# A change to a kernel

A Trainium2 kernel in raw Bass. Each change is traced through the code before it is run; then its result is given, and at the end why.

## The inputs

From the reference program:

~~~python
D_MODEL = 2048
BATCH = 1
SEQ = 256
DEPTH = 1
LRU_WIDTH = 2560
LRU_HEADS = 20
LRU_HEAD_DIM = LRU_WIDTH // LRU_HEADS
LRU_CONV = 4
LRU_CONV_LEFT = 2
LRU_C = 8.0
CONV_WIDTH = 2048
CONV_GROUPS = 16
SHORT_CONV = 3
SHORT_CONV_LEFT = 1
D_FF = 4 * D_MODEL
ALPHA = float((2 * DEPTH) ** 0.25)
BETA = float((8 * DEPTH) ** -0.25)
LN_EPS = 1e-5
SPLIT_SIZES = (LRU_WIDTH, CONV_WIDTH, CONV_WIDTH, CONV_WIDTH, D_MODEL, D_MODEL)
SPLIT_POINTS = tuple(int(v) for v in np.cumsum(SPLIT_SIZES)[:-1])
IN_COLS = int(sum(SPLIT_SIZES))
_first_inputs = first_inputs
_narrow_inputs = first_inputs
HEAD_DIM = 64
A_HEADS = 8
A_WIDTH = A_HEADS * HEAD_DIM
DILATED_PAIRS = ((128, 1), (512, 4), (2048, 16))
B_WIDTH = 512
CONV_WIDTH_2 = 31
C_Q_HEADS = 16
C_KV_HEADS = 2
C_WIDTH = C_Q_HEADS * HEAD_DIM
C_WINDOW = 128
MIX_WIDTH = A_WIDTH + B_WIDTH + C_WIDTH
IN_WIDTH = sum(IN_WIDTHS)
D_FF_2 = -(-(8 * D_MODEL) // (3 * 256)) * 256
BLOCK = 128
EPS = 1e-6
def setup_inputs(seed=0):
    out = dict(first_inputs(seed))
    for name, value in second_inputs(seed + 1).items():
        if name != "x":
            out[name + "_2"] = value
    return out
def setup_inputs(seed=0):
    import zlib
    import numpy as np
    out = dict(_drawn_inputs(seed))
    spreads = {}
    factors = {'mlp_b2': 8.0,
     'norm1_g_2': 8.0,
     'w_in_2': 8.0,
     'a_q_g_2': 8.0,
     'a_k_g_2': 8.0,
     'conv_w_2': 8.0,
     'conv_b_2': 200.0,
     'conv_ln_g_2': 200.0,
     'conv_ln_b_2': 200.0,
     'c_q_g_2': 8.0,
     'c_k_g_2': 8.0,
     'c_sinks_2': 21.434,
     'w_out_2': 8.0,
     'norm2_g_2': 8.0,
     'w_gate_2': 8.0,
     'w_up_2': 8.0,
     'w_down_2': 8.0}
    for name, (base, spread) in spreads.items():
        noise = np.random.default_rng([zlib.crc32(name.encode()), seed]).standard_normal(out[name].shape)
        drawn = base * np.exp(spread * noise) if base else spread * noise
        out[name] = __import__('jax').numpy.asarray(drawn.astype(out[name].dtype))
    for name, factor in factors.items():
        out[name] = (out[name] * factor).astype(out[name].dtype)
    return out
~~~

## The kernel

This version passes the check below. Parts that the changes do not touch are left out, as marked.

~~~python
from contextlib import ExitStack
import numpy as np
import concourse.bass as bass
from concourse import mybir
P = 128
S = 256
D = 2048
LRU_W, LRU_HEADS = 2560, 20
CONV_W = 2048
D_FF = 4 * D
D_FF2 = 5632
A_HEADS, C_HEADS, C_KV, HD = 8, 16, 2, 64
# ... lines 13 to 43 left out
class Steps:
# ... lines 45 to 50 left out
    def need(self, n=None):
        self.eng.wait_ge(self.sem, self.base + (self.n if n is None else n))
    def enter(self, i, per):
        self.before, self.per = self.base + self.n, per
# ... lines 55 to 60 left out
def ds(a, n):
    return slice(a, a + n) if isinstance(a, int) else bass.ds(a, n)
def build(nc, x_in, prm_in, const_in, w8, w10, out):
    with ExitStack() as ctx:
# ... lines 65 to 79 left out
        (series, _, b3), (hh,), (mx, x_res), (res, bconv, probs, probs_t, vt), (_, squares2) = in_turn(
# ... lines 81 to 85 left out
            [("res", [P, KT, S], F32),
             ("bconv", [P, 4, S], F32),
             ("probs", [P, 3, 2, 3 * P], F32),
             ("probs_t", [P, 2, 2, 3 * P], F32),
             ("vt", [P, 2, 5, P], F32)],
# ... lines 91 to 144 left out
        GA = ctx.enter_context(nc.psum_tensor("ps_a", [P, SN, 512], F32))
# ... lines 146 to 159 left out
        const_ready = sem("const_ready")
        exp_lam = sem("exp_lam")
        xx_hi, xx_lo = sem("xx_hi"), sem("xx_lo")
        u_made, u_hi, u_lo = sem("u_made"), sem("u_hi"), sem("u_lo")
        gate_out = sem("gate_out")
        a_ready, sq_ready = sem("a_ready"), sem("sq_ready")
        tanh_ready, one_minus, root_ready = sem("tanh_ready"), sem("one_minus"), sem("root_ready")
        h_sum, h_hi, h_lo = sem("h_sum"), sem("h_hi"), sem("h_lo")
        vg_made, vg_hi, vg_lo = sem("vg_made"), sem("vg_hi"), sem("vg_lo")
        merged, m_turned, m_kept, m_hi, m_lo = (sem(n) for n in ("merged", "m_turned", "m_kept", "m_hi", "m_lo"))
        z_half, z_kept, acc_out = sem("z_half"), sem("z_kept"), sem("acc_out")
        x_back, x_turned = [sem(f"x_back{s}") for s in range(SN)], sem("x_turned")
        seed_turned, seed_kept = sem("seed_turned"), sem("seed_kept")
        norm_var, norm_sd, norm_scale, norm_tok0, norm_tok1, norm_turned, norm_kept, norm_kept1 = (
            [sem(f"{k}{n}") for n in range(2)]
            for k in ("ln_var", "ln_sd", "ln_scale", "ln_tok0_", "ln_tok1_", "ln_turned", "ln_kept",
                      "ln_kept1_"))
        first_hi, first_lo = sem("first_hi"), sem("first_lo")
        first_turned, first_kept, first_kept1 = sem("first_turned"), sem("first_kept"), sem("first_kept1")
        ff_made, ff_hi, ff_lo, res_seed = sem("ff_made"), sem("ff_hi"), sem("ff_lo"), sem("res_seed")
        nsq, nvar, nsd = ([sem(f"{k}{n}") for n in range(4)] for k in ("norm_sq", "norm_var", "norm_sd"))
        bg_made, bg_sig, b_made = sem("bg_made"), sem("bg_sig"), sem("b_made")
        b_sum, b_mean, b_cent, b_sq, b_var, b_sd, b_norm, b_silu = (
            sem(n) for n in ("b_sum", "b_mean", "b_cent", "b_sq", "b_var", "b_sd", "b_norm", "b_silu"))
        tok_sum, tok_root, tok_ready = sem("tok_sum"), sem("tok_root"), sem("tok_ready")
        head_sq, head_var, head_sd, head_norm, head_turned, head_kept, v_kept = (
            sem(n) for n in ("head_sq", "head_var", "head_sd", "head_norm", "head_turned", "head_kept", "v_kept"))
        score_psum, score_out, peak_ready, exp_done = (
            sem(n) for n in ("score_psum", "score_out", "peak_ready", "exp_done"))
        p_scaled, pt_psum, pt_out, o_psum = (sem(n) for n in ("p_scaled", "pt_psum", "pt_out", "o_psum"))
        mix_hi, mix_lo = sem("mix_hi"), sem("mix_lo")
        sq_summed, b_part = sem("sq_summed"), sem("b_part")
        b_hi, b_lo = sem("b_hi"), sem("b_lo")
        rms_ready = sem("rms_ready")
        gate_sum, gate_act = sem("gate_sum"), sem("gate_act")
        tile_done, tile_out = sem("tile_done"), sem("tile_out")
        out_done = sem("out_done")
        XX_H1, XX_N1, XX_N2 = range(3)
        Q0 = 142
        HEADS_END = (4, 12, 20, 28, 36)
        V_END, MIX_AT = 44, 44
        PAIRS = [(cqt[:, t, :], ckt[:, 0, :], 4, 1) for t in range(8)] + [(aqt[:, t, :], akt[:, t, :], t, 0) for t in range(4)]
        PAIRS_AT, EVERY = 16, 3
        B_MEAN_AT, B_VAR_AT = 45, 48
        MIX_PIECES = ([(0, p) for p in range(4, 8)] + [(1, p) for p in range(4, 8)]
                      + [(s, p) for p in (0, 2, 3, 1) for s in range(2)])
        MIX_END = MIX_AT + len(MIX_PIECES)
        WO_BANKS = (GA[:, 0:2, :], GB[:, 2:4, :], GB[:, 0:2, :], GA[:, 2:4, :])
        W2_BANKS = (GB[:, 0:2, :], GB[:, 2:4, :], GA[:, 0:2, :], GA[:, 2:4, :])
        def normed_tile(b, j):
            return GA[:, 2 * (b % 2) + j % 2, (j // 2) * S:(j // 2) * S + S]
        def heads_of(x):
            return GB[:, 2:4, 0:P] if x == 0 else GB[:, 2 * (x % 2 == 0):2 * (x % 2 == 0) + 2, :]
        def mix_tile(k):
            return xx[:, k, :] if k < 8 else mixc[:, k - 8, :]
        def mixed(n):
            return mix_tile(n + 8 if n < 8 else n - 8)
        def pair_at(m, late):
# ... lines 218 to 225 stand in the diff
            def quad(q, src, at, width):
                for r in range(RING):
                    sp.wait_ge(lo_even if r % 2 == 0 else lo_odd, 2 * q - 1 + r // 2)
                    sp.dma_start(w_raw[:, r, 0:width], src[ds(at + r, 1), :, :].rearrange("a p n -> (a p) n")
                                 ).then_inc(raw_in[r], 16)
            for b in range(8):
                if b >= 4:
                    sp.wait_ge(lo_even if b % 2 == 0 else lo_odd, 1 + (b - 4) // 2)
                sp.dma_start(zz[:, 2 * b:2 * b + 2, :], x_in[:, 2 * b:2 * b + 2, :]).then_inc(x_loaded[b], 16)
                sp.dma_start(w_raw[:, b % 4, 0:N8], w8[b, :, :]).then_inc(raw_in[b % 4], 16)
            sp.dma_start(prm[:, :], prm_in).then_inc(params_in, 16)
            for k in range(2):
                quad(2 + k, w8, 8 + 4 * k, N8)
            sp.dma_start(const[:, :], const_in).then_inc(const_in_sem, 16)
            with sp.Fori(0, 4) as i:
                for k in range(2):
                    quad(6 * i + 4 + k, w10, 8 * i + 4 * k, N10)
                for k in range(4):
                    quad(6 * i + 6 + k, w8, 16 * i + 16 + 4 * k, N8)
            for k in range(2):
                quad(28 + k, w10, 32 + 4 * k, N10)
            with sp.Fori(0, 4) as i:
                quad(i + 30, w8, 4 * i + 80, N8)
            with sp.Fori(0, 4) as i:
                for k in range(2):
                    quad(8 * i + 34 + k, w8, 24 * i + 96 + 4 * k, N8)
                for k in range(2):
                    quad(8 * i + 36 + k, w10, 8 * i + 40 + 4 * k, N10)
                for k in range(4):
                    quad(8 * i + 38 + k, w8, 24 * i + 104 + 4 * k, N8)
            def four(q, pieces):
                for r, at in enumerate(pieces):
                    sp.wait_ge(lo_even if r % 2 == 0 else lo_odd, 2 * q - 1 + r // 2)
                    sp.dma_start(w_raw[:, r, 0:N8], w8[at, :, :]).then_inc(raw_in[r], 16)
            def again(s):
                sp.dma_start(x_res[:, s % 2, :, :], x_in[:, SN * s:SN * s + SN, :]).then_inc(x_back[s], 16)
            sp.wait_ge(pe_piece, 4 * 62)
            again(0)
            again(1)
            for q in range(66, 74):
                if q in (70, 72):
                    sp.wait_ge(x_turned, q // 2 - 34)
                    again(q // 2 - 33)
                quad(q, w8, 4 * (q - 66) + 192, N8)
            with sp.Fori(0, 68) as i:
                quad(i + 74, w8, 4 * i + 224, N8)
            for q, was in enumerate((152, 148, 149, 150, 151, 142, 143, 144, 145, 146, 147), Q0):
                four(q, range(4 * was - 72, 4 * was - 68))
            for q in range(4):
                four(q + 153, [4 * 153 - 72 + 8 * s + p for s, p in MIX_PIECES[4 * q:4 * q + 4]])
            with sp.Fori(0, 70) as i:
                quad(i + 157, w8, 4 * i + 556, N8)
            for j in range(3):
                sp.wait_ge(strip_out, outs(E_FF2 + 63 + j))
                sp.dma_start(out[:, 4 * j:4 * j + 4, :], res[:, 4 * j:4 * j + 4, :]).then_inc(out_done, 16)
            for j in range(4):
                sp.wait_ge(tile_out, j + 1)
                sp.dma_start(out[:, 12 + j, :], res[:, 12 + j, :]).then_inc(out_done, 16)
            sp.wait_ge(out_done, 112)
        @block.tensor
        def _(pe):
# ... lines 287 to 295 left out
            def strip(q, e, group, src, kt, need, per=8, gates_of=None, gates_in=None, nout=SN, free=None,
                      free_bank=None, r0=0, ks=None, at=0, turns=True, by_pairs=False):
                tiles = [(k, j) for k in ks or range(kt) for j in range(nout)]
                main = per if gates_of is None else per - 2
                if free is not None:
# ... lines 301 to 304 left out
                def high(p, needed, begins, by_bank=False):
# ... lines 306 to 308 left out
                    for o, (k, j) in sorted(order, key=lambda o: o[1][1]) if by_bank else order:
                        if j == 0:
                            needed(k)
                        if k == 0 and free_bank is not None:
                            free_bank(j)
                        last = nc.tensor.matmul(group[:, j, :], w_hi[:, r, o * P:o * P + P], moving(src, at + k),
                                                start=begins and k == 0, stop=not begins and k == kt - 1)
                    return last
                def low(p, needed, begins):
                    piece, r = slot(p)
                    lo_ready(piece, r)
                    for o, (k, j) in enumerate(pieces[p]):
                        if j == 0:
                            needed(k)
                        last = nc.tensor.matmul(group[:, j, 0:S], w_lo[:, r, o * P:o * P + P],
                                                moving(src, at + k)[:, 0:S], start=begins and k == 0,
                                                stop=not begins and k == kt - 1)
                    return last
                if not by_pairs:
                    for p in range(len(pieces)):
                        if p % 2 == 0 or not turns:
                            high(p, need, True, free_bank is not None and p == 0)
# ... lines 331 to 334 left out
                        if gates_of is not None:
# ... lines 336 to 349 left out
            def gate_pair(s, e, group, g, r):
# ... lines 351 to 356 left out
                for kind in range(2):
                    cols = slice((8 + kind) * P, (9 + kind) * P)
                    dst, hd = group[:, g % 4, kind * S:kind * S + S], g // 2
                    nc.tensor.matmul(dst, w_hi[:, r, cols], uu[:, hd, 0:S], start=True, stop=False)
                    nc.tensor.matmul(dst, w_hi[:, r, cols], uu[:, hd, S:2 * S], start=False, stop=False)
                    last = nc.tensor.matmul(dst, w_lo[:, r, cols], uu[:, hd, 0:S], start=False, stop=True)
# ... lines 363 to 394 left out
            def token_pieces(pieces, banks, src, kt, need, apart=None, begun=False):
                for q, r, _ in pieces:
                    piece_ready(q, r)
                in_turn = [(run, t, r, run is runs[-1]) for _, r, runs in pieces for run in runs for t in range(2)]
                if apart is not None:
                    in_turn.sort(key=lambda o: o[1])
                for o, ((k, to, at, n), t, r, ends) in enumerate(in_turn):
                    if to == 0 and t == 0:
                        need(k)
                    hi, lo = w_hi[:, r, at:at + n], w_lo[:, r, at:at + n]
# ... lines 405 to 411 left out
                    elif apart is not None and o == len(in_turn) // 2 - 1:
                        last.then_inc(apart, 1)
            def by_token(q, banks, src, kt, need, per=8, nout=SN, beside=None, apart=None, begun=False):
# ... lines 415 to 424 left out
                single = len(pieces) if apart is None else len(pieces) - 2
                for p in range(single):
                    if beside is not None:
                        beside(4 * (q - Q0) + p)
                    token_pieces(pieces[p:p + 1], banks, src, kt, need, begun=begun)
                if apart is not None:
# ... lines 431 to 551 left out
                                continue
                            for _, r, runs in pieces:
                                if first and pair == 0 and (c, r) in ((0, 2), (0, 3), (1, 1), (1, 2)):
                                    if (c, r) == (0, 2):
                                        pe.wait_ge(strip_out, outs(e + 2))
                                    turn_seed(((0, 2), (0, 3), (1, 1), (1, 2)).index((c, r)))
                                token_pieces([(q + 4 + pair + c, r, runs)], W2_BANKS[n], ff, 8, need_ff(2 * i))
            mlp(0, True)
            with pe.Fori(0, 7) as i:
                mlp(i + 1)
            pe.wait_ge(acc_out, 37)
            keep_busy(9, GB[:, 0, :])
            turn_normed(1, 0)
            turn_normed(1, 1)
            keep_busy(3, GB[:, 0, :])
            def rms_beside(n, at, need, ready, src, bank):
                def need_and_sum(k):
                    need(k)
                    if k == at:
                        ready()
                        pe.wait_ge(sq_summed, n - 1)
                        column_sum(src[:, 0, :], nvar[n], bank)
                        if n == 2:
                            for blk in range(2):
                                last = nc.tensor.matmul(GB[:, 1, 2 * blk:2 * blk + 2], src[:, 0, blk * P:blk * P + P],
                                                        ones[:, 0:2], start=True, stop=True)
                            last.then_inc(tok_sum, 1)
                return need_and_sum
            strip(138, E_IN2, GB, xx, KT, need_normed(1), free=lambda: pe.wait_ge(acc_out, 37), turns=False)
            pe.wait_ge(const_ready, 1)
            strip(140, E_IN2 + 1, GA, xx, KT, rms_beside(2, 8, nothing, lambda: pe.wait_ge(strip_out, outs(E_IN2 + 1)),
                                                         squares, GB[:, 0, 0:S]))
            pe.wait_ge(const_in_sem, 16)
            def turn_heads(x):
                pe.wait_ge(head_norm, x + 1)
                for j in range(SN if x else 1):
                    for t in range(2):
                        bank = 2 * (x % 2 == 0) + j // 2
                        last = nc.tensor.transpose(GB[:, bank, (j % 2) * S + t * P:(j % 2) * S + t * P + P],
                                                   hnb[:, t, j * P:j * P + P], ident)
                last.then_inc(head_turned, 1)
            def scores(n):
                qt, kt_, _, _ = PAIRS[n]
                if n in (0, 4, 8):
                    pe.wait_ge(head_kept, {0: 2, 4: 3, 8: 5}[n])
                if n == 0:
                    pe.wait_ge(strip_out, outs(E_IN2 + 2))
                if n >= 1:
                    pe.wait_ge(score_out, n)
                if PAIRS_AT + EVERY * n > B_MEAN_AT:
                    pe.wait_ge(b_mean, 1)
                if PAIRS_AT + EVERY * n > B_VAR_AT:
                    pe.wait_ge(b_sd, 1)
                for hd in range(2):
                    part = slice(64 * hd, 64 * hd + 64)
                    nc.tensor.matmul(GA[:, hd, 0:P], qt[part, 0:P], kt_[part, 0:P], start=True, stop=True)
                    last = nc.tensor.matmul(GA[:, hd, P:3 * P], qt[part, P:S], kt_[part, 0:S], start=True, stop=True)
                last.then_inc(score_psum, 1)
            def transposes(n):
                pe.wait_ge(p_scaled, n + 1)
# ... lines 612 to 618 stand in the diff
                        last = nc.tensor.transpose(GA[:, 2 + hd, cols], probs[:, n % 3, hd, cols], ident)
# ... lines 620 to 650 stand in the diff
                    column_sum(bpart[:, 0, :], b_sum, GA[:, 1, 0:S])
                if m == B_VAR_AT:
                    pe.wait_ge(score_out, 11)
                    pe.wait_ge(b_part, 2)
                    column_sum(bpart[:, 0, :], b_var, GA[:, 1, 0:S])
            pe.wait_ge(strip_out, outs(E_IN2 + 1))
            by_token(Q0, GB[:, 2:4, :], xx, KT, nothing, nout=2, beside=beside)
            pe.wait_ge(nsd[2], 1)
            pe.wait_ge(tok_root, 1)
            by_token(Q0 + 1, GB[:, 0:2, :], xx, KT, nothing, beside=beside)
            pe.wait_ge(head_kept, 1)
            pe.wait_ge(v_kept, 1)
            by_token(Q0 + 3, GB[:, 2:4, :], xx, KT, nothing, beside=beside)
            pe.wait_ge(head_kept, 2)
            by_token(Q0 + 5, GB[:, 0:2, :], xx, KT, nothing, beside=beside)
            pe.wait_ge(head_kept, 3)
            by_token(Q0 + 7, GB[:, 2:4, :], xx, KT, nothing, beside=beside)
            pe.wait_ge(head_kept, 4)
            by_token(Q0 + 9, GB[:, 0:2, :], xx, KT, nothing, beside=beside)
            def need_mix(k):
                if 4 <= k < 8:
                    pe.wait_ge(b_hi, 1)
                    pe.wait_ge(b_lo, 1)
                else:
                    n = k - 8 if k >= 8 else k + 8
                    pe.wait_ge(mix_hi, n + 1)
                    pe.wait_ge(mix_lo, n + 1)
            def narrow_piece(m, banks, p):
                q, r = Q0 + m // 4, m % 4
                tiles = [(2 * p + o // SN, o % SN, slice(o * P, o * P + P)) for o in range(8)]
                hi_ready(q, r)
                if p == 4:
                    for j in range(0, SN, 2):
                        nc.tensor.matmul(banks[:, j // 2, :], w_hi[:, r, 0:P], zero[:, 0:1].to_broadcast([P, 2 * S]),
                                         start=True, stop=False)
                for half_at in (0, S):
                    for k, j, cols in tiles:
                        if half_at == 0 and j == 0:
                            need_mix(k)
                        nc.tensor.matmul(banks[:, j // 2, (j % 2) * S:(j % 2) * S + S], w_hi[:, r, cols],
                                         mix_tile(k)[:, half_at:half_at + S], start=False, stop=False)
                lo_ready(q, r)
                for k, j, cols in tiles:
                    last = nc.tensor.matmul(banks[:, j // 2, (j % 2) * S:(j % 2) * S + S], w_lo[:, r, cols],
                                            mix_tile(k)[:, 0:S], start=False, stop=k == 3 and j % 2 == 1)
                last.then_inc(pe_piece, 1)
            for m, (s, p) in enumerate(MIX_PIECES, MIX_AT):
                beside(m)
                if p == 4:
                    pe.wait_ge(*((head_kept, 5) if s == 0 else (v_kept, 2)))
                narrow_piece(m, GB[:, 2 - 2 * s:4 - 2 * s, :], p)
            strip(157, E_MIX + 2, GA, mix_tile, KT, nothing, free=lambda: pe.wait_ge(mix_lo, 12))
            strip(159, E_MIX + 3, GB, mix_tile, KT, nothing, free=out_before(E_MIX + 3))
            def need_n2(k):
                if k % 4 == 0:
                    pe.wait_ge(xx_hi, 4 * XX_N2 + k // 4 + 1)
                    pe.wait_ge(xx_lo, 4 * XX_N2 + k // 4 + 1)
            def down(q, e, n, first, tiles=range(4), strips=range(4)):
                for j in strips:
                    strip(q + j // 2, e + j, psum[(j + first) % 2], ff, 4, need_ff(n + 16), free=out_before(e + j),
                          r0=2 * (j % 2), at=tiles[0])
# ... lines 712 to 724 left out
            for r in (2, 3):
                hi_ready(226, r)
                lo_ready(226, r)
                for j in range(SN):
                    for k in (2 * r - 4, 2 * r - 3):
                        cols = slice((k % 2 * SN + j) * P, (k % 2 * SN + j) * P + P)
# ... lines 731 to 736 left out
        @block.scalar
        def _(act):
# ... lines 739 to 751 left out
            def hi_of(dst, src, made, n, done):
                act.wait_ge(made, n)
                act.activation(dst, src, ACT.Copy).then_inc(done, 1)
# ... lines 755 to 763 left out
            hi_of(uu[:, :, 0:S], uf[:, :, :], u_made, 1, u_hi)
# ... lines 765 to 767 left out
            def of_r(dst, s, function, way):
                for hd in range(SN):
                    c = way * HT + hd - 4 + 4 * s
                    last = act.activation(dst[:, way, hd, :], gates[:, hd, way, 0, :], function,
                                          scale=decay[:, ds(c, 1)])
                return last
            def three(s, q, e, odd, conv, wide):
                main, other = (GA, GB) if odd else (GB, GA)
                for g in range(8):
# ... lines 777 to 781 left out
                    hd, way = g // 2, g % 2
                    for kind, name in enumerate(("b_a", "b_x")):
                        last = act.activation(gates[:, hd, way, kind, :], other[:, g % 4, kind * S:kind * S + S],
                                              ACT.Sigmoid, bias=prm[:, ds(COL[name] + way * HT + hd - 4 + 4 * s, 1)])
# ... lines 786 to 803 left out
                if conv:
                    hi_of(uu[:, :, 0:S], uf[:, :, :], u_made, s + 1, u_hi)
# ... lines 806 to 812 left out
                hi_of(hh[:, ds(4 * s - 4, 4), 0:S], gates[:, :, 0, 0, :], h_sum, s, h_hi)
# ... lines 814 to 819 left out
            def v_hi(b):
                if b == 0:
                    act.wait_ge(h_lo, 6)
                hi_of(vv[:, 4 * b:4 * b + 4, 0:S], v32[:, 4 * b:4 * b + 4, :], vg_made, min(b + 1, 3), vg_hi)
# ... lines 824 to 960 left out
            def mlp(i, first=False, last=False):
                q, e = 8 * i + 74, 2 * i + E_MLP
                for k in range(2):
# ... lines 964 to 967 left out
                    hi_of(ff[:, 4 * k:4 * k + 4, 0:S], hid[:, k, :, :], ff_made, 2 * i + k + 1, ff_hi)
# ... lines 969 to 989 left out
            mlp(7, last=True)
            for t in range(2):
                root(1, t)
                if t == 0:
                    normalise(1, 0)
                    normalise(1, 1)
            split(138, 2)
            first_blocks(1, 138)
            for b in range(4):
                res_square(2, b)
                split(140, b)
            halves(E_IN2, 4 * 140, GB)
            splits(141)
            split(142, 0)
            rms_root(2, GB[:, 0, 0:S])
            act.wait_ge(tok_sum, 1)
            act.activation(tok_sd[:, :, :].rearrange("p b c -> p (b c)"), GB[:, 1, 0:4], ACT.Sqrt, scale=1.0 / D,
                           bias=eps[:, 1:2]).then_inc(tok_root, 1)
            splits(142, N8, (1, 2))
            halves(E_IN2 + 1, 4 * 142, GA)
            def exps(n):
                act.wait_ge(peak_ready, n + 1)
                b = n % 3
                for hd in range(2):
                    for blk, cols in ((0, slice(0, P)), (1, slice(P, 3 * P))):
                        last = act.activation(probs[:, b, hd, cols], probs[:, b, hd, cols], ACT.Exp,
                                              bias=negm[:, b, blk, hd:hd + 1], accum_out=rsum[:, b, blk, hd:hd + 1])
                if PAIRS[n][3]:
                    for hd in range(2):
                        c = COL["sinks"] + n + 8 * hd
                        last = act.activation(sink[:, b, :, hd], negm[:, b, :, hd], ACT.Exp, bias=prm[:, c:c + 1])
                last.then_inc(exp_done, 1)
            def turned_probs(n):
                act.wait_ge(pt_psum, n + 1)
                if n >= 2:
                    act.wait_ge(o_psum, n - 1)
                act.activation(probs_t[:, n % 2, :, :], GA[:, 2:4, 0:3 * P], ACT.Copy).then_inc(pt_out, 1)
            def head_squares(x):
                act.wait_ge(pe_piece, 4 * Q0 + HEADS_END[x])
                act.activation(hsq[:, :, 0:P] if x == 0 else hsq[:, :, :], heads_of(x), ACT.Square).then_inc(head_sq, 1)
            def head_roots(x):
                n = 8 if x else 2
                act.wait_ge(head_var, x + 1)
                act.activation(hsd[:, :, 0:n], hsum[:, :, 0:n], ACT.Sqrt).then_inc(head_sd, 1)
            def keep_heads(x):
                act.wait_ge(head_turned, x + 1)
                if x == 0:
                    act.activation(ckt[:, 0, :], GB[:, 2, 0:S], ACT.Copy, scale=gqk[:, 1:2]).then_inc(head_kept, 1)
                else:
                    dst = (cqt[:, 0:4, :], cqt[:, 4:8, :], aqt[:, :, :], akt)[x - 1]
                    src = heads_of(x).rearrange("p b (j s) -> p (b j) s", j=2)
                    act.activation(dst, src, ACT.Copy, scale=gqk[:, 0:1] if x == 4 else 1.0).then_inc(head_kept, 1)
            def keep_values(end, tiles, banks):
                act.wait_ge(pe_piece, 4 * Q0 + end)
                act.wait_ge(tok_ready, 1)
                for blk in range(2):
                    last = act.activation(vt[:, blk, tiles, :].rearrange("p n c -> p (n c)"), banks[:, blk, :], ACT.Copy,
                                          scale=tok_r[:, blk, 0:1])
                last.then_inc(v_kept, 1)
# ... lines 1049 to 1060 stand in the diff
                    head_squares(HEADS_END.index(m))
                if m - 3 in HEADS_END:
                    keep_heads(HEADS_END.index(m - 3))
                n = pair_at(m, 1)
                if n is not None:
                    exps(n)
                if m - 1 in HEADS_END:
                    head_roots(HEADS_END.index(m - 1))
                if m == 2:
                    act.wait_ge(bg_made, 1)
                    act.activation(bug[:, 4:8, :], bug[:, 4:8, :], ACT.Sigmoid).then_inc(bg_sig, 1)
                if m == B_MEAN_AT:
                    act.wait_ge(b_sum, 1)
                    act.activation(bmean[:, :], GA[:, 1, 0:S], ACT.Copy, scale=1.0 / (4 * P)).then_inc(b_mean, 1)
                if m == B_VAR_AT:
                    act.wait_ge(b_var, 1)
                    act.activation(bsdev[:, :], GA[:, 1, 0:S], ACT.Sqrt, scale=1.0 / (4 * P), bias=eps[:, 1:2]
                                   ).then_inc(b_sd, 1)
                if m == B_VAR_AT + 3:
                    act.wait_ge(b_norm, 1)
                    act.activation(bconv[:, :, :], bconv[:, :, :], ACT.Silu).then_inc(b_silu, 1)
                    hi_of(xx[:, 4:8, 0:S], bconv[:, :, :], b_silu, 1, b_hi)
            def next_inputs(b):
                act.wait_ge(strip_out, outs(E_MIX + b + 1))
                gained_hi(x2, b, "n2_g")
                res_square(3, b)
            for m in range(MIX_END):
                if m == B_MEAN_AT + 2:
                    act.wait_ge(b_cent, 1)
                    act.activation(bsq[:, :, :], bconv[:, :, :], ACT.Square).then_inc(b_sq, 1)
                split(Q0 + (m + 3) // 4, (m + 3) % 4)
                beside(m)
            split(157, 3)
            next_inputs(0)
            splits(158, N8, (0, 1))
            next_inputs(1)
            splits(158, N8, (2, 3))
            splits(159, N8, (0, 1, 2))
            halves(E_MIX + 2, 4 * 159, GA)
            split(159, 3)
            split(160, 0)
            next_inputs(2)
            splits(160, N8, (1, 2, 3))
            splits(161, N8, (0, 1, 2))
            halves(E_MIX + 3, 4 * 161, GB)
            split(161, 3)
            next_inputs(3)
            def silu(n):
                act.wait_ge(gate_sum, n + 1)
                act.activation(hid[:, 0, :, :], hid[:, 0, :, :], ACT.Silu).then_inc(gate_act, 1)
            def ff_hi_of(n, at=0):
                hi_of(ff[:, at:at + 4, 0:S], hid[:, 1, :, :], ff_made, 17 + n, ff_hi)
            splits(162)
            splits(163, N8, (0, 1))
            rms_root(3, GB[:, 1, 0:S])
            splits(163, N8, (2, 3))
            halves(E_FF2, 4 * 163, GA)
            split(164, 0)
            silu(0)
# ... lines 1120 to 1148 left out
        @block.vector
        def _(dve):
# ... lines 1151 to 1170 left out
            def lo_of(dst, src, hi, n, hi_sem, done):
                dve.wait_ge(hi_sem, n)
                dve.tensor_tensor(dst, src, hi.bitcast(F32), ALU.subtract).then_inc(done, 1)
# ... lines 1174 to 1181 left out
            for b in range(8):
                lo_of(xx[:, 2 * b:2 * b + 2, S:2 * S], zz[:, 2 * b:2 * b + 2, :], xx[:, 2 * b:2 * b + 2, 0:S],
# ... lines 1184 to 1218 left out
            def conv_u(s, k):
                for hd in range(SN):
                    y, x, w = uf[:, hd, :], padded[:, hd, k:k + S], column("lru_w", k * HT + hd + 4 * s)
                    if k == 0:
                        ins = dve.tensor_scalar(y, x, w, column("lru_b", hd + 4 * s), ALU.mult, ALU.add)
                    else:
                        own.need(u_taps[hd])
                        ins = dve.scalar_tensor_tensor(y, x, w, y, ALU.mult, ALU.add)
                    if k == 3 and hd == SN - 1:
                        ins.then_inc(u_made, 1)
                    else:
                        u_taps[hd] = own.done(ins)
# ... lines 1231 to 1242 left out
            def times(e, group, dst, vg=True, between=None):
                dve.wait_ge(half_out, e + 1)
                dve.tensor_tensor(half[:, :, :], group[:, :, 0:S], half[:, :, :], ALU.add).then_inc(strip_out, 1)
                if between is not None:
# ... lines 1247 to 1258 left out
            lo_of(uu[:, :, S:2 * S], uf[:, :, :], uu[:, :, 0:S], 1, u_hi, u_lo)
# ... lines 1260 to 1264 left out
            def three(s, q, e, odd, last_heads):
# ... lines 1266 to 1274 left out
                def scans(way, order):
                    for hd in range(SN):
                        own.done(dve.tensor_tensor_scan(gates[:, hd, way, 0, order], aa[:, way, hd, order],
                                                        tt[:, way, hd, order], 0.0, ALU.mult, ALU.add))
# ... lines 1279 to 1284 left out
                times_u(slice(0, 2))
# ... lines 1286 to 1295 left out
                times_u(slice(2, 4))
# ... lines 1297 to 1311 left out
                if not last_heads:
                    lo_of(uu[:, :, S:2 * S], uf[:, :, :], uu[:, :, 0:S], s + 1, u_hi, u_lo)
# ... lines 1314 to 1328 left out
                scans(0, slice(None))
                low(23)
                scans(1, slice(None, None, -1))
# ... lines 1332 to 1337 left out
                def hh_low():
                    lo_of(hh[:, heads_now, S:2 * S], gates[:, :, 0, 0, :], hh[:, heads_now, 0:S], s, h_hi, h_lo)
# ... lines 1340 to 1356 left out
            def v_lo(b):
                lo_of(vv[:, 4 * b:4 * b + 4, S:2 * S], v32[:, 4 * b:4 * b + 4, :], vv[:, 4 * b:4 * b + 4, 0:S],
# ... lines 1359 to 1383 left out
            def m_lo_of(b):
                hi = mx[:, 4 * b:4 * b + 4, 0:S]
                if b < 3:
                    lo_of(mx[:, 4 * b:4 * b + 4, S:2 * S], m32[:, 4 * b:4 * b + 4, :], hi, b + 1, m_hi, m_lo)
# ... lines 1388 to 1483 left out
            def add_tokens(i, q, n, t, count):
# ... lines 1485 to 1492 left out
                blocks = slice(0, 2) if t is None else t
                dve.tensor_tensor(zt[:, blocks, n, :], W2_BANKS[n][:, blocks, :], zt[:, blocks, n, :], ALU.add
                                  ).then_inc(acc_out, 1)
            def mlp(i, first=False, last=False):
                q, e = 8 * i + 74, 2 * i + E_MLP
                for k in range(2):
# ... lines 1499 to 1510 left out
                    lo_of(ff[:, 4 * k:4 * k + 4, S:2 * S], hid[:, k, :, :], ff[:, 4 * k:4 * k + 4, 0:S],
# ... lines 1512 to 1589 left out
                    if k == TAPS2 - 1:
                        ins.then_inc(b_made, 1)
                    else:
                        tap_of[tile] = own.done(ins)
            def taps_by(m):
                return max(0, min(4 * TAPS2, 4 * (m - 2) if m < 12 else 36 if m < 15 else 36 + (88 * (m - 14) + 28) // 29))
            def prepare(n):
                kind, b = PAIRS[n][3], n % 3
                dve.wait_ge(score_psum, n + 1)
                if n >= 3:
                    dve.wait_ge(pt_psum, n - 2)
                dve.tensor_tensor(probs[:, b, :, :], GA[:, 0:2, 0:3 * P],
                                  masks[:, kind, :].unsqueeze(1).to_broadcast([P, 2, 3 * P]), ALU.add).then_inc(score_out, 1)
                dve.wait_ge(score_out, n + 1)
                own.done(dve.reduce_max(peak[:, b, 0, :], probs[:, b, :, 0:P], AX.X))
                own.done(dve.reduce_max(peak[:, b, 1, :], probs[:, b, :, P:3 * P], AX.X))
                own.need()
                if kind == 0:
                    last = dve.tensor_scalar(negm[:, b, :, :], peak[:, b, :, :], -1.0, None, ALU.mult)
                else:
                    for hd in range(2):
                        last = dve.tensor_scalar(negm[:, b, :, hd], peak[:, b, :, hd], column("sinks", n + 8 * hd),
                                                 -1.0, ALU.max, ALU.mult)
                last.then_inc(peak_ready, 1)
            def scale_probs(n):
                b = n % 3
                dve.wait_ge(exp_done, n + 1)
                if PAIRS[n][3]:
                    own.done(dve.tensor_tensor(rsum[:, b, :, :], rsum[:, b, :, :], sink[:, b, :, :], ALU.add))
                    own.need()
                own.done(dve.reciprocal(rsum[:, b, :, :], rsum[:, b, :, :]))
                own.need()
                for blk, cols in ((0, slice(0, P)), (1, slice(P, 3 * P))):
                    part = probs[:, b, :, cols]
                    last = dve.tensor_tensor(part, part, rsum[:, b, blk, :].unsqueeze(2).to_broadcast(
                        [P, 2, cols.stop - cols.start]), ALU.mult)
                last.then_inc(p_scaled, 1)
            def head_variance(x):
                n = 8 if x else 2
                dve.wait_ge(head_sq, x + 1)
                own.done(dve.tensor_reduce(hsum[:, :, 0:n], hsq[:, :, 0:64 * n].rearrange("p b (h d) -> p b h d", d=HD),
                                           AX.X, ALU.add))
                own.need()
                dve.tensor_tensor(hsum[:, :, 0:n], hsum[:, :, 0:n], eps_d[:, :, 0:1].to_broadcast([P, 2, n]),
                                  ALU.add).then_inc(head_var, 1)
            def norm_heads(x):
                n = 8 if x else 2
                dve.wait_ge(head_sd, x + 1)
                own.done(dve.reciprocal(hrn[:, :, 0:n], hsd[:, :, 0:n]))
                own.need()
                if x:
                    dve.wait_ge(head_turned, x)
                dve.tensor_tensor(hnb[:, :, 0:64 * n].rearrange("p b (h d) -> p b h d", d=HD),
                                  heads_of(x).rearrange("p b (h d) -> p b h d", d=HD),
                                  hrn[:, :, 0:n].unsqueeze(3).to_broadcast([P, 2, n, HD]), ALU.mult).then_inc(head_norm, 1)
            def part_of(tiles):
                own.done(dve.tensor_tensor(bpart[:, :, :], tiles[:, 0:2, :], tiles[:, 2:4, :], ALU.add))
                own.need()
                dve.tensor_tensor(bpart[:, 0, :], bpart[:, 0, :], bpart[:, 1, :], ALU.add).then_inc(b_part, 1)
# ... lines 1649 to 1655 stand in the diff
                    norm_heads(HEADS_END.index(m - 1))
                if m == 2:
                    dve.wait_ge(bg_sig, 1)
                    own.need()
                    own.done(dve.tensor_tensor(bpad[:, :, 30:30 + S], bug[:, 0:4, :], bug[:, 4:8, :], ALU.mult))
                    own.need()
                taps(taps_by(m - 1), taps_by(m))
                if m == B_MEAN_AT - 1:
                    dve.wait_ge(b_made, 4)
                    part_of(bconv)
                if m == B_MEAN_AT + 1:
                    dve.wait_ge(b_mean, 1)
                    dve.tensor_tensor(bconv[:, :, :], bconv[:, :, :], each_token(bmean), ALU.subtract).then_inc(b_cent, 1)
                if m == B_VAR_AT + 1:
                    dve.wait_ge(b_sd, 1)
                    own.done(dve.reciprocal(bmean[:, :], bsdev[:, :]))
                    own.need()
                    own.done(dve.tensor_tensor(bconv[:, :, :], bconv[:, :, :], each_token(bmean), ALU.mult))
                if m == B_VAR_AT + 2:
                    own.need()
                    for j in range(4):
                        last = dve.tensor_scalar(bconv[:, j, :], bconv[:, j, :], column("cln_g", j), column("cln_b", j),
                                                 ALU.mult, ALU.add)
                    last.then_inc(b_norm, 1)
                if m == B_VAR_AT + 4:
                    lo_of(xx[:, 4:8, S:2 * S], bconv[:, :, :], xx[:, 4:8, 0:S], 1, b_hi, b_lo)
            def mixed_in(b, banks):
                tiles = res[:, 4 * b:4 * b + 4, :]
                dve.wait_ge(pe_piece, 4 * Q0 + MIX_END - 1 + b)
                dve.tensor_tensor(tiles, banks.rearrange("p b (j s) -> p (b j) s", j=2), tiles, ALU.add).then_inc(strip_out, 1)
                dve.wait_ge(strip_out, outs(E_MIX + b + 1))
                gained_lo(x2, b, 4 * XX_N2, "n2_g")
                narrow.append(E_MIX + b)
            for m in range(MIX_END):
                n = pair_at(m, 2)
                if n is not None:
                    scale_probs(n)
                n = pair_at(m, 0)
                if n is not None:
                    prepare(n)
                if m == B_VAR_AT - 1:
                    dve.wait_ge(b_sq, 1)
                    part_of(bsq)
                lo(Q0 + (m + 3) // 4, (m + 3) % 4)
                beside(m)
            mixed_in(0, GB[:, 2:4, :])
            lo(157, 3)
            mixed_in(1, GB[:, 0:2, :])
            los(158)
            los(159, N8, (0, 1, 2))
            add_total(E_MIX + 2, GA, res[:, 8:12, :])
            lo(159, 3)
            lo(160, 0)
            gained_lo(x2, 2, 4 * XX_N2, "n2_g")
            los(160, N8, (1, 2, 3))
            los(161, N8, (0, 1, 2))
            add_total(E_MIX + 3, GB, res[:, 12:16, :])
            lo(161, 3)
# ... lines 1714 to 1727 left out
            def up_strip(q, e, n):
                strip_before(q, e, GB, hid[:, 1, :, :])
                up_product(n)
                lo_of(ff[:, 0:4, S:2 * S], hid[:, 1, :, :], ff[:, 0:4, 0:S], 17 + n, ff_hi, ff_lo)
# ... lines 1732 to 1758 left out
            lo_of(ff[:, 4:8, S:2 * S], hid[:, 1, :, :], ff[:, 4:8, 0:S], 27, ff_hi, ff_lo)
# ... lines 1760 to 1766 left out
        @block.gpsimd
# ... lines 1768 to 1800 left out
def lay_out(a):
# ... lines 1802 to 1807 left out
    for s in range(1, 6):
        main = tiles_of(strip(w_lru, s) if s < 5 else strip(w_b, 0)).reshape(8, 8, P, P)
        heads = slice(4 * (s - 1), 4 * s)
# ... lines 1811 to 1820 left out
    for i in range(8):
        rows = slice(8 * P * i, 8 * P * (i + 1))
# ... lines 1823 to 1825 left out
    at = np.cumsum([0, 512, 512, 512, 512, 512, 1024, 128, 128])
    aq, ak, av, bu, bg, cq, ck, cv = (w2[:, at[k]:at[k + 1]] for k in range(8))
# ... lines 1828 to 1873 left out
~~~

## The check

Each version is built for the chip and then run in the instruction-level simulator with its race detector on. The run must end, and the outputs must be finite and agree with the reference within bounds. A version can fail by a data race, a semaphore race, a deadlock, NaN or inf, wrong values, a read of memory that it has not written, or a refusal by the build. The simulator fills memory that was never written with NaN and refuses most reads of bytes that still belong to an earlier tile.

## Change 1, to the kernel above

~~~diff
--- before.py
+++ after.py
@@ -218,8 +218,8 @@
             n, rest = divmod(m - PAIRS_AT - late, EVERY)
             return n if rest == 0 and 0 <= n < len(PAIRS) else None
         def values_at(m):
-            n = pair_at(m, 8)
-            return 11 if m == PAIRS_AT + EVERY * 11 + 7 else None if n == 11 else n
+            n, last = pair_at(m, 9), pair_at(m, 8)
+            return last if last is not None and last >= 9 else n if n is not None and n < 9 else None
         block = ctx.enter_context(nc.Block())
         @block.sync
         def _(sp):
@@ -612,7 +612,7 @@
                 if n >= 1:
                     pe.wait_ge(pt_out, n)
                 if n >= 2:
-                    pe.wait_ge(mix_lo, n - 1)
+                    pe.wait_ge(mix_lo, n - 1 if n < 10 else n)
                 for hd in range(2):
                     for c in range(3):
                         cols = slice(c * P, c * P + P)
@@ -620,31 +620,30 @@
                 last.then_inc(pt_psum, 1)
             def values(n):
                 v = PAIRS[n][2]
-                pe.wait_ge(pt_out, min(n + 2, 12))
+                pe.wait_ge(pt_out, n + 1)
                 if n >= 1:
                     pe.wait_ge(mix_lo, n)
                 if n in (0, 8):
                     pe.wait_ge(v_kept, 1 + (n == 8))
-                for hd in range(2):
-                    part = slice(64 * hd, 64 * hd + 64)
-                    nc.tensor.matmul(GA[part, 2, 0:S], vt[:, 0, v, part], probs_t[:, n % 2, hd, 0:S], start=True, stop=False)
-                for hd in range(2):
-                    part = slice(64 * hd, 64 * hd + 64)
-                    last = nc.tensor.matmul(GA[part, 2, P:S], vt[:, 1, v, part], probs_t[:, n % 2, hd, S:S + P],
-                                            start=False, stop=True)
+                for keys, block in ((0, 0), (0, 1), (1, 1)):
+                    at = (keys + block) * P
+                    for hd in range(2):
+                        part = slice(64 * hd, 64 * hd + 64)
+                        last = nc.tensor.matmul(GA[part, 2 + block, 3 * P:4 * P], vt[:, keys, v, part],
+                                                probs_t[:, n % 2, hd, at:at + P], start=keys == 0, stop=keys == block)
                 last.then_inc(o_psum, 1)
             def beside(m):
                 if m - 3 in HEADS_END:
                     turn_heads(HEADS_END.index(m - 3))
-                n = pair_at(m, 4)
-                if n is not None:
-                    transposes(n)
                 n = values_at(m)
                 if n is not None:
                     values(n)
                 n = pair_at(m, 0)
                 if n is not None:
                     scores(n)
+                n = pair_at(m, 6)
+                if n is not None:
+                    transposes(n)
                 if m == B_MEAN_AT:
                     pe.wait_ge(score_out, 10)
                     pe.wait_ge(b_part, 1)
@@ -1049,12 +1048,12 @@
             def beside(m):
                 if m == V_END:
                     keep_values(V_END, slice(0, 4), GB[:, 0:2, :])
+                n = pair_at(m, 6)
+                if n is not None:
+                    turned_probs(n)
                 n = values_at(m)
                 if n is not None:
-                    hi_of(mixed(n)[:, 0:S], GA[:, 2, 0:S], o_psum, n + 1, mix_hi)
-                n = pair_at(m, 4)
-                if n is not None:
-                    turned_probs(n)
+                    hi_of(mixed(n)[:, 0:S].rearrange("p (b t) -> p b t", b=2), GA[:, 2:4, 3 * P:4 * P], o_psum, n + 1, mix_hi)
                 if m in HEADS_END:
                     if m == HEADS_END[0]:
                         keep_values(m, slice(4, 5), GB[:, 2:4, P:2 * P])
@@ -1649,7 +1648,8 @@
             def beside(m):
                 n = values_at(m)
                 if n is not None:
-                    lo_of(mixed(n)[:, S:2 * S], GA[:, 2, 0:S], mixed(n)[:, 0:S], n + 1, mix_hi, mix_lo)
+                    parts = mixed(n).rearrange("p (h b t) -> p h b t", h=2, b=2)
+                    lo_of(parts[:, 1, :, :], GA[:, 2:4, 3 * P:4 * P], parts[:, 0, :, :], n + 1, mix_hi, mix_lo)
                 if m in HEADS_END:
                     head_variance(HEADS_END.index(m))
                 if m - 1 in HEADS_END:
~~~

### Trace

**Step 1. The hunks.**
- H1, `values_at`: pairs 0..8 move to m = 16+3n+9; pairs 9..11 to m = 16+3n+8.
- H2, `transposes`: the `mix_lo` target becomes n for n ≥ 10.
- H3, PE `values`: waits `pt_out` n+1; six matmuls write `GA[part, 2+block, 384:512]`. PE `beside` order becomes values, scores, transposes (late 6, formerly 4).
- H4, ACT `beside`: `turned_probs` at late 6, now before `hi_of`, which reads `GA[:, 2:4, 384:512]`.
- H5, DVE `lo_of` reads the same PSUM region into `parts[:, 1]`.

**Step 2. Timetable.** MIX_PIECES has 4+4+8 = 16 entries, so MIX_END = 60.
- scores(n), prepare(n): m = 16+3n. exps(n): 17+3n. scale_probs(n): 18+3n.
- transposes(n), turned_probs(n): 22+3n, so 22, 25, ..., 46 (n=8), 49, 52, 55.
- values(n), hi, lo: 25+3n for n<9, so 25, 28, ..., 49 (n=8); then 51, 54, 57. `last` fires at m = 24+3n and `n` at 25+3n, so no pair repeats or drops.

PE order for n<9 at m = 25+3n: values(n), scores(n+3), transposes(n+1). ACT order at that m: turned_probs(n+1), hi(n).

**Step 3. Can the waits cycle?**
- m=25: values(0) needs `pt_out` ≥ 1, from turned_probs(0) at m=22. transposes(1) needs `pt_out` ≥ 1 and `p_scaled` ≥ 2 (m=21). turned_probs(1) needs `pt_psum` ≥ 2, made by transposes(1).
- m=28: values(1) needs `pt_out` ≥ 2 and `mix_lo` ≥ 1 (m=25). transposes(2) needs `mix_lo` ≥ 1. turned_probs(2) needs `o_psum` ≥ 1.
- m=52: transposes(10) needs `mix_lo` ≥ 10, from lo(9) at 51. m=55: transposes(11) needs 11, from lo(10) at 54.
- prepare(n) at 16+3n needs `pt_psum` ≥ n−2, made by transposes(n−3) at 13+3n.
- values(8) needs `v_kept` 2, from m=44.
- `need_mix`: m=44..51 have p 4..7, k 8..15, pairs 0..7. m=44 needs `mix_lo` ≥ 2, m=47 needs 8; lo(7) is at m=46. m=52 (p=0) needs 9 and 10, from m=49 and 51. p=1 at m=58 needs 11 and 12, from 54 and 57.

Each target is produced at the same or an earlier m by work that does not depend on the waiter. No cycle appears.

**Step 4. Values and accumulation flags.** Blocks of `probs_t`: columns 0:128 are queries 0 × keys 0, 128:256 queries 1 × keys 0, 256:384 queries 1 × keys 1. The new `at` values are 0, 128, 256.
- (0,0): bank 2, start and stop.
- (0,1): bank 3, start.
- (1,1): bank 3, accumulates.

The Trainium skill, "PSUM — Partial Sum Buffer", states that a first matmul clears written-bits over the bank on the quadrants it writes, and leaves data alone. hd 0 writes partitions 0–63 and hd 1 writes 64–127, so the second start leaves the first group's bits intact. No transpose sits between (0,1) and (1,1). Transposes cover columns 0:384 only, so the result at 384:512 survives them. The arithmetic equals the old one.

**Step 5. Shapes.** `mixed(n)[:, 0:S]` becomes [128, 2, 128], matching `GA[:, 2:4, 384:512]`, whose middle step of 512 fp32 is the next bank of the same partition. `parts[:, 0]` is columns 0:256 and `parts[:, 1]` is 256:512. `lo_of` has one PSUM input. Both regions are written by values(n) before any read. The operands are legal.

**Step 6. Same bytes.**
- values(n) overwrites 384:512 after `mix_lo` ≥ n, which means lo(n−1) finished; lo waits `mix_hi`, so hi(n−1) finished too.
- transposes(n) overwrites 0:384 after `pt_out` ≥ n.
- turned_probs(n) overwrites slot n%2 after `o_psum` ≥ n−1, which is values(n−2).
- prepare(n) overwrites `probs` slot n%3 after transposes(n−3).

Every byte-level hazard has its wait.

**Step 7. Same banks, different columns.** The same skill page warns that two engines in one bank × quadrant collide even on disjoint columns, reads included. All five users now share banks 2 and 3. Each pair is tested.

- transposes(n+1) against hi(n), lo(n), n<9: both PE steps fall in one m, and transposes(n+1) waits only `mix_lo` ≥ n. Can hi(n) read while it writes? On ACT, `turned_probs(n+1)` precedes hi(n) and starts with `act.wait_ge(pt_psum, n + 1)`, here n+2, an increment attached to the last transpose. hi(n) cannot issue before that wait passes, and lo(n) follows through `mix_hi`. Matmuls complete in program order, so all six transposes are done. This covers n=8 at m=49 also.
- transposes(n+2) against hi(n), lo(n): it waits `mix_lo` ≥ n+1. Closed.
- Pairs 9..11: ACT does hi(9) at m=51, before turned_probs(10) at 52, so the ACT ordering no longer helps. H2 supplies it: transposes(10) waits `mix_lo` ≥ 10 and transposes(11) waits 11.
- values(n) against turned_probs(n): `pt_out` ≥ n+1. Against turned_probs(n+1): that read waits for transposes(n+1), which follows values(n) on PE in every case (25/25, 49/49, 51/52, 54/55). values(9) at 51 waits `pt_out` ≥ 10 and `mix_lo` ≥ 9; values(11) waits 12 and 11.
- lo(n) on DVE against turned_probs(n+1) on ACT, n<9: both read banks 2–3. lo(n) waits on hi(n)'s completion. hi(n) follows turned_probs(n+1) on ACT, whose queue the PSUM page calls strict FIFO; that gives the order of starting. hi(n) is the immediate neighbour behind it, and no wait on `pt_out` stands between them. The old code had the same kind of pair reversed, so it gives no cover. The order rests on ACT processing hi(n)'s PSUM reads after those of the earlier copy; whether completion of a later activation implies completion of the earlier one, the Trainium skill does not say in those words. This is a read against a read; it stays the weakest link.
- lo(n) against turned_probs(n+2): that read waits for transposes(n+2), which waited `mix_lo` ≥ n+1. For n=9, turned_probs(10) waits transposes(10), after `mix_lo` ≥ 10. Closed.

**Step 8. Banks 0–1 and the ends.** scores and prepare keep their times. `column_sum` at m=45 and 48 waits `score_out` 10 and 11, from m=43 and 46, unchanged. First use of banks 2–3 is transposes(0), after scores(0) waited `strip_out`. `strip(157, ...)` waits `mix_lo` ≥ 12 before reusing GA; turned_probs(11) finished before values(11). No memory is added.

**Step 9. Forecast.** No deadlock, flag fault, shape fault or unwritten read was found. The riskiest new access is hi(n) and lo(n) reading banks 2–3 in the same m as transposes(n+1) writes them; `act.wait_ge(pt_psum, n + 1)` in the reordered ACT `beside` closes it for n<9, and the H2 line closes it for the late pairs. The residual risk is a bank conflict between lo(n) and turned_probs(n+1), ordered only through ACT's queue. The version is expected to pass, with a data race as the likeliest alternative.

Verdict before the run: it passes the check (chance of passing: 80 in 100).

### Result

The version passed the check. It also gave the right result on a Trainium2 chip.

## Why change 1 passed

A near version failed with a data race:

~~~text
PsumBankConflict: PSUM bank conflict (core 0): Activation READ(ps_a) and the earlier PE WRITE(ps_a) both use PSUM bank 2, partitions 0-31, and nothing orders them: the earlier instruction is PE instruction #8961 and engine Activation is only synchronized with PE instructions through #8954.
Prior Instruction I-6950 :  PE Matmult out=[dt.float32@ps_a_set+1280:[[2048, 128], [1, 128]]] in=[dt.float32@const_set:[[898, 128], [1, 128]], dt.float32@probs_set+1024:[[2304, 128], [1, 128]]] start_tensor_calc=True stop_tensor_calc=True is_transpose=True tile_size=(128, 128) tile_position=(0, 0) 
[cut]
~~~

From that version to this one:

~~~diff
--- before.py
+++ after.py
@@ -612,4 +612,6 @@
                 if n >= 1:
                     pe.wait_ge(pt_out, n)
+                if n >= 2:
+                    pe.wait_ge(mix_lo, n - 1 if n < 10 else n)
                 for hd in range(2):
                     for c in range(3):
@@ -1047,10 +1049,10 @@
                 if m == V_END:
                     keep_values(V_END, slice(0, 4), GB[:, 0:2, :])
+                n = pair_at(m, 6)
+                if n is not None:
+                    turned_probs(n)
                 n = values_at(m)
                 if n is not None:
                     hi_of(mixed(n)[:, 0:S].rearrange("p (b t) -> p b t", b=2), GA[:, 2:4, 3 * P:4 * P], o_psum, n + 1, mix_hi)
-                n = pair_at(m, 6)
-                if n is not None:
-                    turned_probs(n)
                 if m in HEADS_END:
                     if m == HEADS_END[0]:
~~~

The change moves the values result to `GA[:, 2:4, 3 * P:4 * P]`, beside the transposed probabilities in columns 0:384 of banks 2 and 3, and puts `transposes(n+1)` after `values(n)` and `scores(n+3)` in one PE `beside` call for pairs 0 to 8. The deciding rule, from the Trainium skill, "PSUM — Partial Sum Buffer": two engines on one bank × quadrant collide even on disjoint columns.

The near version ran `hi_of` first in ACT's `beside`. That read waits only on `o_psum`, so ACT was ordered behind `values(n)` alone. The message fits: an Activation read of bank 2 synchronized through PE #8954, against transpose #8961 (I-6950). Its output offset 1280 = 2×512+256 is bank 2, columns 256:384; its source offset 1024 = 768+256 is `probs` slot 1, head 0. That is likely `transposes(1)` against `hi_of` of pair 0 at m = 25.

Here `turned_probs(n)` comes first, and its `act.wait_ge(pt_psum, n + 1)` holds ACT until all six transposes finish, covering pairs 0 to 8. The `mix_lo` wait in `transposes`, absent from the near version, keeps later transposes behind earlier hi and lo reads, with target n for n = 10, 11. Its removal alone: not run.

The trace in hindsight. The forecast was right. Step 7 decided it: it named the `pt_psum` wait ahead of hi(n) and the `mix_lo` target for late pairs, the two things the near version lacked.

Step 1 says that pairs 9..11 move to 16+3n+8. That is false for pairs 9 and 10, which were there already; pair 11 goes from m = 56 to 57. Step 3, "m=47 needs 8", holds (k = 14, 15, pairs 6, 7).

Step 7, "same kind of pair reversed", is false: in the old code turned_probs(n+1), at m = 23+3n, also came before hi(n), at 24+3n or later, and values(n) waited `pt_out` ≥ n+2, so lo(n) was ordered behind that copy by semaphores, not by ACT's queue alone. The change drops that wait to n+1.

The doubt on lo(n) against turned_probs(n+1): the detector raised nothing, but whether it tests a read against a read is not shown; the chip gave right values, without showing why. Step 8's `column_sum` line holds: its waits and its bank are printed, though the helper's body is left out.

To carry over. When a change packs a second result into spare columns of a PSUM bank, list every writer and reader of that bank, not of those bytes, and find a semaphore chain for each cross-engine pair per trip. Reordering calls on one engine can add or remove such a chain.
